# A change to a kernel

A Trainium2 kernel in raw Bass. Each change is traced through the code before it is run; then its result is given, and at the end why.

## The inputs

From the reference program:

~~~python
D_MODEL = 1024
BATCH = 1
SEQ = 256
DEPTH = 2
M_HEADS = 4
M_HEAD_DIM = 256
M_WIDTH = M_HEADS * M_HEAD_DIM
M_CHUNK = 128
CONV_WIDTH = 5
ATT_SLOTS = 8
ATT_HEAD_DIM = 64
ATT_PATTERNS = ((128, 1), (512, 4), (2048, 16))
N_PATTERNS = 3
ATT_HEADS = ATT_SLOTS * N_PATTERNS
ATT_WIDTH = ATT_HEADS * ATT_HEAD_DIM
ATT_OUT = ATT_SLOTS * ATT_HEAD_DIM
D_FF = -(-8 * D_MODEL // (3 * 256)) * 256
DN_ALPHA = (2 * DEPTH) ** 0.25
DN_BETA = (8 * DEPTH) ** -0.25
LN_EPS = 1e-5
NEG = -1e30
IN_SECTIONS = (2 * M_WIDTH, M_WIDTH, M_WIDTH, 4 * M_HEADS, 3 * ATT_WIDTH, 2 * D_MODEL)
N_IN = sum(IN_SECTIONS)
CTX_LEN = 256
GRID_W = 64
N_MIXERS = 4
MLP_HIDDEN = 4 * D_MODEL
N_MOD = 6
NORM_EPS = 1e-6
NEG_INF = -1e30
ATTN_HEADS = 16
ATTN_KV_HEADS = 4
ATTN_GROUP = ATTN_HEADS // ATTN_KV_HEADS
HEAD_DIM = D_MODEL // ATTN_HEADS
WINDOW = 128
ATTN_BLOCK = 128
ROPE_BASE = 10000.0
ROPE_AXIS_DIM = HEAD_DIM // 2
ROPE_FREQS = ROPE_AXIS_DIM // 2
GLA_HEADS = 4
GLA_VAL_DIM = D_MODEL
def setup_inputs(seed=0):
    out = dict(first_inputs(seed))
    for name, value in second_inputs(seed + 1).items():
        if name != "x":
            out[name + "_2"] = value
    return out
def setup_inputs(seed=0):
    import zlib
    import numpy as np
    out = dict(_drawn_inputs(seed))
    spreads = {}
    factors = {'conv_w': 5.326,
     'conv_b': 58.199,
     'gn_w': 8.0,
     'b_ada': 5.21,
     'g_pre_mix_2': 4.575,
     'g_post_mix_2': 6.206,
     'g_pre_mlp_2': 6.005,
     'g_post_mlp_2': 6.824,
     'attn_sink_2': 8.0,
     'gla_gate_bias_2': 3.632,
     'gla_g_norm_2': 40.021}
    for name, (base, spread) in spreads.items():
        noise = np.random.default_rng([zlib.crc32(name.encode()), seed]).standard_normal(out[name].shape)
        drawn = base * np.exp(spread * noise) if base else spread * noise
        out[name] = jnp.asarray(drawn.astype(out[name].dtype))
    for name, factor in factors.items():
        out[name] = (out[name] * factor).astype(out[name].dtype)
    return out
~~~

## The kernel

This version passes the check below. Parts that the changes do not touch are left out, as marked.

~~~python
import concourse.bass as bass
import concourse.mybir as mybir
import numpy as np
from contextlib import ExitStack
F32 = mybir.dt.float32
ALU = mybir.AluOpType
ACT = mybir.ActivationFunctionType
AX = mybir.AxisListType
P = 128
D = 1024
KD = D // P
T = 256
NT = T // P
DEPTH = 2
PW = 512
LN_EPS = 1e-5
# ... lines 17 to 20 left out
M_WIDTH = M_HEADS * M_DIM
# ... lines 22 to 59 left out
    for half in range(2):
# ... lines 61 to 102 left out
def first_constants():
    i = np.arange(P)
    ident = np.eye(P)
# ... lines 106 to 114 left out
    for tt in range(NT):
        rows = tc[tt * P:tt * P + P]
        for g, (win, dil) in enumerate(PATTERNS):
            cols = np.arange(T) if g == 0 else rows
# ... lines 119 to 126 left out
    at, out = 0, {}
# ... lines 128 to 133 left out
M, ARENA = memory([("RING", RING * KH * PW), ("ADAW", ADA_SLOTS * 2 * CK), ("JUNK", CK), ("CROW", 3 * CK),
# ... lines 135 to 142 left out
STAGES = [*(f"layer {l}" for l in range(DEPTH)), "attn", "gla"]
def minis(n):
    return [(h, s) for h in range(M_HEADS) for s, lag in ((3, 5), (2, 4), (1, 3), (0, 1)) if n == 2 * h + lag]
class Progress:
    phase = ""
    def __init__(self, engine, marks):
        self.engine, self.marks, self.count, self.phase_now = engine, marks, 0, ""
    def step(self, name=None):
        self.count += 1
        if name is not None:
            self.marks[Progress.phase, self.engine, name] = self.count
        return 1
    def drained(self, key):
        if key is None:
            return self.step()
        self.marks[Progress.phase, "drainer", key] = self.engine
        return self.step(key + " drained")
    def at(self, name):
        return self.marks.get((Progress.phase, self.engine, name), 1)
    def start(self, phase):
        self.over()
        Progress.phase, self.count, self.phase_now = phase, 0, phase
# ... lines 165 to 167 left out
    def of(self, phase, name):
        return self.marks.get((phase, self.engine, name), 1)
def program(nc, a, out, marks):
    with ExitStack() as ctx:
        def sem(name):
            return ctx.enter_context(nc.semaphore(name))
        arena = ctx.enter_context(nc.sbuf_tensor("arena", [P, ARENA], F32))
        banks = [ctx.enter_context(nc.psum_tensor(f"bank{i}", [P, 512], F32)) for i in range(8)]
        pe_of, act_of, dve_of = ({s: sem(f"{e}_done {s}") for s in STAGES} for e in ("pe", "act", "dve"))
# ... lines 177 to 185 left out
        params_in, prev_in = sem("params_in"), sem("prev_in")
        small_in, par2_in = sem("small_in"), sem("par2_in")
        PE, AC, DV = (Progress(n, marks) for n in ("pe", "act", "dve"))
# ... lines 189 to 200 left out
        ident, ones, upper, lower = (cst[:, P * i:P * i + P] for i in range(4))
# ... lines 202 to 206 left out
        colA, colB, colT = (area(M["COLS"] + KD * i, KD) for i in range(3))
        grow = area(M["GROW"], 2, D)
        H = area(M["H"], NT, D)
# ... lines 210 to 216 left out
        stats = area(M["STAT"], 24)
        mv = area(M["STAT"] + 24, NT, 2)
        rstd = area(M["STAT"] + 28, NT)
        UT = area(M["UT"], KD, T)
# ... lines 221 to 225 left out
        VM = area(M["VM"], NT, M_WIDTH)
# ... lines 227 to 231 left out
        SC = [area(M["QK"] + NT * PW * i, NT, PW) for i in range(2)]
# ... lines 233 to 241 left out
        var, newton = area(M["GATE"] + 240, NT), area(M["GATE"] + 242, NT)
# ... lines 243 to 320 left out
        def settled(engine, stage):
            engine.wait_ge(pe_of[stage], PE.of(stage, "end"))
            engine.wait_ge(act_of[stage], AC.of(stage, "end"))
            engine.wait_ge(dve_of[stage], DV.of(stage, "end"))
        def norm_places(tag):
            return aux({"attn": G0 + 12288, "gla": G0, "attn mlp": M2["UT2"], "gla mlp": M2["UT2"]}[tag])
        def tile(key):
            return banks[marks.get((Progress.phase, "bank", key), 0)]
# ... lines 329 to 344 stand in the diff
                else:
                    ins = nc.tensor.matmul(out, lhsT, rhs, start=start, stop=stop)
                if done:
                    ins.then_inc(pe_done, PE.step(done + " full"))
                elif st["free"]:
                    ins.then_inc(panels_free, st["free"])
                    st["free"] = 0
            def panel(k=KD):
                w = []
                for h in range(0, k, KH):
                    n = st["panel"]
                    st["panel"] += 1
                    pe.wait_ge(panel_in[n % RING], 16 * (n // RING + 1))
                    w += [ring[:, n % RING, i, :] for i in range(min(KH, k - h))]
                return w
            def wide():
                n = st["panel"]
                st["panel"] += 1
                pe.wait_ge(panel_in[n % RING], 16 * (n // RING + 1))
# ... lines 364 to 375 stand in the diff
                    for i in range(k):
                        mm(ps[:, j * T:j * T + T], w[i][:, cols + (2 * n + j) * P:cols + (2 * n + j + 1) * P], x[:, i, :],
                           start=(i == 0), stop=(i == k - 1), done=key if j == 1 and i == k - 1 else None)
            def token_tile(key, w, tt, x, k=KD):
                ps = open_tile(key)
# ... lines 381 to 383 left out
            def transposes(tag):
                for i in range(4):
                    key = f"{tag} {i}"
                    ps = open_tile(key)
# ... lines 388 to 397 stand in the diff
            def pe_mini(h, s):
                if s == 0:
                    pe.wait_ge(dve_done, DV.at(f"diag {h}"))
                    ps = open_tile(f"A {h}")
                    mm(ps[:, :], ones, diag[:, :, :].rearrange("p a b -> p (a b)"), done=f"A {h}")
                    pe.wait_ge(act_done, AC.at("silu 7"))
                    ps = open_tile(f"S {h}")
# ... lines 405 to 414 left out
                elif s == 2:
                    pe.wait_ge(act_done, AC.at(f"PTT {h} drained"))
                    if h == 0:
                        for n in range(4):
                            pe.wait_ge(act_done, AC.at(f"VM {n} drained"))
# ... lines 420 to 424 left out
                else:
                    pe.wait_ge(dve_done, DV.at(f"hn {h}"))
                    ps = open_tile(f"HT {h}")
                    for j in range(4):
                        mm(ps[:, j * P:j * P + P], hn[:, j % 2, (j // 2) * P:(j // 2) * P + P], ident, t=True,
# ... lines 430 to 432 left out
            for l in range(DEPTH):
                PE.start(f"layer {l}")
# ... lines 435 to 467 stand in the diff
                for tt in range(NT):
                    for i in range(KD):
                        mm(ps[:, tt * 16:tt * 16 + 16], UT[:, i, tt * P:tt * P + P], w_gate[:, i, :],
                           start=(i == 0), stop=(i == KD - 1), done="G" if tt == 1 and i == KD - 1 else None)
                for p in range(4):
                    w = panel()
                    for n in range(2):
                        feature_tiles(f"QK {2 * p + n}", w, n, UT)
# ... lines 476 to 503 left out
                def scores(u):
# ... lines 505 to 507 left out
                    for tt in range(NT):
                        keys = [f"SC {2 * u + e} {tt}" for e in range(2)]
                        tiles = [open_tile(k) for k in keys]
# ... lines 511 to 574 left out
                for p in range(2):
                    for name in ("GA", "GB", "WA", "WB")[2 * (p == 0):]:
# ... lines 577 to 582 left out
                        for n in range(2):
                            x, k = {"WA": (SIG, KD), "WB": (OAT, A_OUT // P)}.get(name, (UT, KD))
                            feature_tiles(f"{name} {2 * p + n}", w, n, x, k)
                        release(w)
                pe.wait_ge(dve_done, DV.at("mix 3"))
                for p in range(2):
                    w = panel()
# ... lines 590 to 601 stand in the diff
                        w3 = w3 or panel()
                        feature_tiles(f"W3 {j}", w3, n, UT)
                        j += 1
                    release(w1 + w3)
                gate_row("g2", adac[:, 5, :])
                for p in range(2):
                    keys = [f"W2 {p} {tt}" for tt in range(NT)]
                    tiles = [open_tile(k) for k in keys]
                    for kg in range(3):
                        kn = min(KD, FFT - KD * kg)
                        w = panel(kn)
                        if kg == 0 and p == 0:
                            pe.wait_ge(dve_done, DV.at("W3 10 drained"))
# ... lines 615 to 621 left out
                pe.sem_inc(panels_free, st["free"])
                st["free"] = 0
            def normed_transposes(tag, dg, tiles_):
                per = 4 // tiles_
                for j in range(KD // per):
                    key = f"{tag} {j}"
                    ps = open_tile(key)
                    for e in range(per):
                        for tt in range(tiles_):
                            pe.wait_ge(dve_done, DV.at(f"dg {tag} {tt}"))
                            ft = per * j + e
# ... lines 633 to 640 left out
            def mlp(tag, tiles_, extra):
                wide = tiles_ * P
# ... lines 643 to 658 left out
                for p in range(2):
                    keys = [f"{tag} out {p} {tt}" for tt in range(tiles_)]
                    tiles = [open_tile(k) for k in keys]
                    for kg in range(MT // KD):
                        w = panel()
                        if p == 0 and kg == 0:
                            pe.wait_ge(act_done, AC.at(f"{tag} hidden"))
                        for tt in range(tiles_):
                            for i in range(KD):
                                k = KD * kg + i
                                mm(tiles[tt][:, :PW], hid[:, k, tt * P:tt * P + P], w[i], start=(k == 0),
                                   stop=(k == MT - 1), done=keys[tt] if k == MT - 1 else None)
                        release(w)
# ... lines 672 to 678 stand in the diff
            pe.wait_ge(par2_in, 32)
            def rotated(m):
                key = f"R {m}"
# ... lines 682 to 684 left out
                ps = open_tile(key)
# ... lines 686 to 721 left out
            for i in range(HEADS + 2):
# ... lines 723 to 735 left out
                if i >= 2:
# ... lines 737 to 739 left out
                    if n == 0:
                        for j in range(2):
                            pe.wait_ge(act_done, AC.at(f"V {j} drained"))
# ... lines 743 to 767 left out
            def attn_extra(j):
                if j == 16:
                    gate_row("g2", adac[:, 5, :])
                    gate_row("g2x", adacx[:, 5, :])
            mlp("mlp", 4, attn_extra)
# ... lines 773 to 779 stand in the diff
            def gz_(h):
                for d in range(2):
                    key = f"Z {h} {d}"
                    ps = open_tile(key)
# ... lines 784 to 786 left out
            for p in range(2):
                w = panel()
# ... lines 789 to 887 left out
        def _(act):
            def func(out, x, f, **kw):
                return nc.scalar.activation(out, x, f, **kw)
            def drain(key, out, f=ACT.Copy):
                return nc.scalar.activation(out, tile(key)[:, :out.free_size()], f)
            def modulated(tag, i):
                act.wait_ge(pe_done, PE.at(f"{tag} {i} full"))
                ps = tile(f"{tag} {i}")
                for j in range(2):
                    ft = 2 * i + j
                    func(UT[:, ft, :], ps[:, j * T:j * T + T], ACT.Identity, scale=colA[:, ft:ft + 1],
                        bias=colB[:, ft:ft + 1]).then_inc(
                        act_done, AC.drained(f"{tag} {i}" if j else None))
            def gate_row(key, x):
                for half in range(2):
# ... lines 903 to 908 stand in the diff
            def act_mini(h, s):
                if s == 0:
                    act.wait_ge(dve_done, DV.at(f"negmax {h}"))
                    for j in range(4):
                        func(Am[:, j // 2, j % 2, :], Am[:, j // 2, j % 2, :], ACT.Exp, bias=small[:, 1, j:j + 1]).then_inc(
                            act_done, AC.step())
                    func(small[:, 3, :], small[:, 2, :], ACT.Exp, scale=-1.0).then_inc(act_done, AC.step(f"exp {h}"))
                elif s == 1:
# ... lines 917 to 921 left out
                elif s == 2:
                    root(f"head {h}")
            def layer_params(l):
                act.dma_start(area(par, NPAR), a["params"][l]).then_inc(params_in, 16)
                if l:
                    act.dma_start(rows[:, :, :].rearrange("p a b -> p (a b)"),
                                  a["ln_prev"][l].partition_broadcast(P)).then_inc(prev_in, 16)
            layer_params(0)
            for l in range(DEPTH):
# ... lines 931 to 938 stand in the diff
                    root("x")
                    for i in range(1, 4):
                        act.wait_ge(pe_done, PE.at(f"T {i} full"))
                        drain(f"T {i}", UT[:, 2 * i:2 * i + 2, :].rearrange("p a b -> p (a b)")).then_inc(
                            act_done, AC.drained(f"T {i}"))
# ... lines 944 to 952 stand in the diff
                        drain(f"O {nj}", SIG[:, 2 * nj:2 * nj + 2, :].rearrange("p a b -> p (a b)"), ACT.Sigmoid).then_inc(
                            act_done, AC.drained(f"O {nj}"))
                    else:
# ... lines 956 to 958 left out
                        act.wait_ge(pe_done, PE.at(f"VM {n} full"))
                        drain(f"VM {n}", VM[:, n % 2, PW * (n // 2):PW * (n // 2) + PW]).then_inc(
                            act_done, AC.drained(f"VM {n}"))
# ... lines 962 to 966 left out
                func(gw[:, 1, :], gw[:, 0, :], ACT.Exp, scale=-1.0).then_inc(act_done, AC.step())
                act.wait_ge(act_done, AC.count)
                func(gw[:, 2, :], gw[:, 1, :], ACT.Ln, bias=1.0).then_inc(act_done, AC.step("softplus"))
# ... lines 970 to 994 left out
                def exponentials_of(u):
                    for n in (2 * u, 2 * u + 1):
                        act.wait_ge(dve_done, DV.at(f"slot negmax {n}"))
                        for tt in range(NT):
                            func(SC[n % 2][:, tt, :], SC[n % 2][:, tt, :], ACT.Exp, scale=A_DIM ** -0.5,
                                bias=att[:, n % 2, 1, tt:tt + 1], accum_out=att[:, n % 2, 2, tt:tt + 1]).then_inc(
# ... lines 1001 to 1041 left out
                turned(3)
                values(3)
                for b in range(2):
# ... lines 1045 to 1057 stand in the diff
                        act.wait_ge(dve_done, DV.at(f"W3 {j - 4} drained"))
# ... lines 1059 to 1065 stand in the diff
                act.wait_ge(pe_done, PE.at(f"{tag} {half} {tt} full"))
                ps = tile(f"{tag} {half} {tt}")
                act.wait_ge(act_done, AC.count)
                func(norm_places(at)[3][:, :PW], ps[:, :PW], ACT.Square, accum_out=ssq[:, half, tt:tt + 1]).then_inc(
                    act_done, AC.step())
            def x_root(tag, at, tt):
# ... lines 1072 to 1075 left out
                func(roots[:, 1, tt:tt + 1], xsq[:, tt:tt + 1], ACT.Sqrt, scale=1.0 / D, bias=RMS_EPS).then_inc(
                    act_done, AC.step(f"{tag} x root {tt}"))
            def norm_roots(tag, at, tiles_, after):
# ... lines 1079 to 1081 left out
                func(aux1[:, :tiles_], ssq[:, 0, :tiles_], ACT.Identity, scale=1.0 / D, bias=RMS_EPS).then_inc(act_done, AC.step())
                for tt in range(tiles_):
                    squares(tag, at, tt, 1)
                    act.wait_ge(act_done, AC.count)
                    func(roots[:, 0, tt:tt + 1], ssq[:, 1, tt:tt + 1], ACT.Sqrt, scale=1.0 / D, bias=aux1[:, tt:tt + 1]).then_inc(
# ... lines 1087 to 1090 left out
            def modulated2(tag, j, tiles_, sec):
                act.wait_ge(pe_done, PE.at(f"{tag} {j} full"))
                ps = tile(f"{tag} {j}")
                if tiles_ == 4:
                    for x, sh in ((0, adac), (1, adacx)):
                        func(UT2[:, j, x * T:x * T + T], ps[:, x * T:x * T + T], ACT.Identity, scale=colX[:, x, j:j + 1],
                            bias=sh[:, sec, j:j + 1]).then_inc(
                            act_done, AC.drained(f"{tag} {j}" if x else None))
                else:
                    for e in range(2):
                        ft = 2 * j + e
                        func(UT2[:, ft, :T], ps[:, e * T:e * T + T], ACT.Identity, scale=colX[:, 0, ft:ft + 1],
                            bias=adac[:, sec, ft:ft + 1]).then_inc(
# ... lines 1104 to 1144 left out
            for i in range(HEADS + 2):
# ... lines 1146 to 1152 left out
                if i < HEADS:
# ... lines 1154 to 1163 left out
                    for tt in range(2):
                        func(con[:, tt, :], ps[:, tt * T:tt * T + T], ACT.Exp, scale=HD ** -0.5,
                            bias=st_[:, 1, 2 + tt:3 + tt], accum_out=st_[:, 2, 2 + tt:3 + tt]).then_inc(
# ... lines 1167 to 1276 left out
        def _(dve):
            V = nc.vector
            st = {"ada": 0}
            def tt_(out, x, y, op):
                return V.tensor_tensor(out, x, y, op)
            def ts(out, x, s1, s2, op0, op1=None):
                return V.tensor_scalar(out, x, s1, s2, op0, op1) if op1 is not None else V.tensor_scalar(out, x, s1, None, op0)
# ... lines 1284 to 1303 left out
            def columns(tag, sec, at=None):
                c = slice(0, KD) if at is None else slice(2 * at, 2 * at + 2)
                g = ln_cols[:, 0 if tag == "T" else 2, c]
                b = ln_cols[:, 1 if tag == "T" else 3, c]
                dve.wait_ge(dve_done, DV.count)
                ts(colT[:, c], adac[:, sec + 1, c], 1.0, None, ALU.add).then_inc(dve_done, DV.step())
                dve.wait_ge(dve_done, DV.count)
                tt_(colA[:, c], colT[:, c], g, ALU.mult).then_inc(dve_done, DV.step())
                tt_(colB[:, c], colT[:, c], b, ALU.mult).then_inc(dve_done, DV.step())
                dve.wait_ge(dve_done, DV.count)
                tt_(colB[:, c], colB[:, c], adac[:, sec, c], ALU.add).then_inc(
                    dve_done, DV.step(f"cols {tag}" if at is None else f"cols {tag} {at}"))
            def modulated(tag, i):
                dve.wait_ge(pe_done, PE.at(f"{tag} {i} full"))
                ps = tile(f"{tag} {i}")
                for j in range(2):
                    ft = 2 * i + j
# ... lines 1321 to 1327 stand in the diff
                for tt in range(NT):
                    tt_(H[:, tt, :], H[:, tt, :], rows[:, 1, :], ALU.add).then_inc(
                        dve_done, DV.step(f"h {tag}" if tt else None))
            def moments(tt):
                for half in range(2):
                    o = 12 * tt + 6 * half
                    V.bn_stats(stats[:, o:o + 6], H[:, tt, PW * half:PW * half + PW]).then_inc(dve_done, DV.step())
            def reciprocal_root(r, root, v, t):
                V.reciprocal(r, root).then_inc(dve_done, DV.step())
                dve.wait_ge(dve_done, DV.count)
                tt_(t, r, r, ALU.mult).then_inc(dve_done, DV.step())
                dve.wait_ge(dve_done, DV.count)
# ... lines 1340 to 1345 stand in the diff
                    V.bn_aggr(mv[:, tt, :], stats[:, 12 * tt:12 * tt + 12]).then_inc(
                        dve_done, DV.step(name + " moments" if tt else None))
                dve.wait_ge(dve_done, DV.count)
                ts(var, mv[:, :, 1], LN_EPS, None, ALU.add).then_inc(dve_done, DV.step())
                dve.wait_ge(act_done, AC.at(name + " root"))
                dve.wait_ge(dve_done, DV.count)
                reciprocal_root(rstd[:, :], rstd[:, :], var, newton)
                dve.wait_ge(dve_done, DV.count)
                for tt in range(NT):
                    ts(H[:, tt, :], H[:, tt, :], mv[:, tt, 0:1], rstd[:, tt:tt + 1], ALU.subtract, ALU.mult).then_inc(
                        dve_done, DV.step(name if tt else None))
            def residual(key, tt, half, g):
# ... lines 1358 to 1362 left out
                tt_(lnt[:, n % 2, :], ps[:, :], grow[:, g, PW * half:PW * half + PW], ALU.mult).then_inc(
# ... lines 1364 to 1366 left out
                stt(x, x, ALPHA, lnt[:, n % 2, :], ALU.mult, ALU.add).then_inc(dve_done, DV.step())
                dve.wait_ge(dve_done, DV.count)
                V.bn_stats(stats[:, 12 * tt + 6 * half:12 * tt + 6 * half + 6], x).then_inc(dve_done, DV.step())
            def make_diag(h):
                if h:
                    dve.wait_ge(pe_done, PE.at(f"A {h - 1} full"))
                for j in range(4):
                    ts(diag[:, j, :], ident, aB[:, 0, j // 2, j % 2, h:h + 1], None, ALU.mult).then_inc(
                        dve_done, DV.step(f"diag {h}" if j == 3 else None))
            def dve_mini(h, s):
# ... lines 1377 to 1413 left out
                elif s == 2:
                    dve.wait_ge(pe_done, PE.at(f"HV {h} full"))
                    ps = tile(f"HV {h}")
                    for tt in range(NT):
                        V.bn_stats(stats[:, 6 * tt:6 * tt + 6], ps[:, tt * T:tt * T + T]).then_inc(dve_done, DV.step())
                    dve.wait_ge(dve_done, DV.count)
                    for tt in range(NT):
                        V.bn_aggr(mv[:, tt, :], stats[:, 6 * tt:6 * tt + 6]).then_inc(
                            dve_done, DV.step(f"head {h} moments" if tt else None))
                    dve.wait_ge(dve_done, DV.count)
                    ts(var, mv[:, :, 1], LN_EPS, None, ALU.add).then_inc(dve_done, DV.step())
                    dve.wait_ge(act_done, AC.at(f"head {h} root"))
# ... lines 1426 to 1433 left out
                elif s == 3:
                    dve.wait_ge(pe_done, PE.at(f"HT {h} full"))
                    ps = tile(f"HT {h}")
                    dve.wait_ge(act_done, AC.at("O 3 drained"))
                    for ft in range(2):
                        x = SIG[:, 2 * h + ft, :]
                        stt(x, ps[:, ft * T:ft * T + T], gn_w[:, 2 * h + ft:2 * h + ft + 1], x, ALU.mult, ALU.mult).then_inc(
                            dve_done, DV.drained(f"HT {h}" if ft else None))
                    if h == M_HEADS - 1:
                        marks[Progress.phase, "dve", "y_m"] = DV.count
            def gate(key):
                marks[Progress.phase, "dve", key] = DV.count
            dve.sem_inc(ada_free, ADA_SLOTS)
            def ada_turn(q, conds, cols=(0, 1)):
                n = st["ada"]
                st["ada"] += cols[-1] == 1
                ada(q, n, conds, cols)
            for l in range(DEPTH):
# ... lines 1452 to 1459 stand in the diff
                    tt_(crow[:, 0, :D], crow[:, 0, :D], csig[0], ALU.mult).then_inc(dve_done, DV.step())
                    dve.wait_ge(x_in, 16)
                    for tt in range(NT):
                        moments(tt)
                    normalise("x")
                    for i in range(4):
# ... lines 1466 to 1471 left out
                        if i == 0:
                            dve.wait_ge(params_in, 16)
                        columns("T", 0, i)
                        if i:
                            dve.wait_ge(act_done, AC.at(f"T {i} drained"))
                            dve.wait_ge(dve_done, DV.count)
                            for ft in (2 * i, 2 * i + 1):
# ... lines 1479 to 1490 stand in the diff
                    ada_turn(q, [("ada", 0)])
                    if q == 11:
# ... lines 1493 to 1496 left out
                for tt in range(NT):
                    tt_(gz[:, tt, :], ps[:, tt * 16:tt * 16 + 16], bg_row, ALU.add).then_inc(
# ... lines 1499 to 1503 left out
                stt(gw[:, 3, :], z, 0.0, gw[:, 2, :], ALU.min, ALU.subtract).then_inc(dve_done, DV.step("lf"))
                for n in range(8):
# ... lines 1506 to 1511 left out
                    for j in range(2):
                        ts(cb[j], ps[:, j * T:j * T + T], w[j][:, 2:3], conv_b[:, 2 * n + j:2 * n + j + 1], ALU.mult,
                            ALU.add).then_inc(
                            dve_done, DV.step())
                    for tap in (0, 1, 3, 4):
# ... lines 1517 to 1519 left out
                        for j in range(2):
                            stt(cb[j][:, lo:hi], ps[:, j * T + lo + d:j * T + hi + d], w[j][:, tap:tap + 1], cb[j][:, lo:hi],
                                ALU.mult, ALU.add).then_inc(
# ... lines 1523 to 1545 left out
                for u in range(SLOTS // 2):
                    for n in (2 * u, 2 * u + 1):
# ... lines 1548 to 1550 left out
                        for tt in range(NT):
                            dve.wait_ge(pe_done, PE.at(f"SC {n} {tt} full"))
                            stt(x[:, tt, :], dist[:, tt, :], float(SLOPES[0, n]) * A_DIM ** 0.5, tile(f"SC {n} {tt}")[:, :],
                                ALU.mult, ALU.add).then_inc(
                                dve_done, DV.drained(f"SC {n} {tt}"))
                        dve.wait_ge(dve_done, DV.count)
                        V.reduce_max(att[:, n % 2, 0, :], x[:, :, :], AX.X).then_inc(dve_done, DV.step())
                        dve.wait_ge(dve_done, DV.count)
                        ts(att[:, n % 2, 1, :], att[:, n % 2, 0, :], -A_DIM ** -0.5, None, ALU.mult).then_inc(
                            dve_done, DV.step(f"slot negmax {n}"))
                    for n in (2 * u, 2 * u + 1):
                        dve.wait_ge(act_done, AC.at(f"slot exp {n}"))
                        V.reciprocal(att[:, n % 2, 3, :], att[:, n % 2, 2, :]).then_inc(dve_done, DV.step())
                        dve.wait_ge(dve_done, DV.count)
                        for tt in range(NT):
                            ts(SC[n % 2][:, tt, :], SC[n % 2][:, tt, :], att[:, n % 2, 3, tt:tt + 1], None, ALU.mult).then_inc(
                                dve_done, DV.step(f"probs {n}" if tt else None))
                for p in range(2):
# ... lines 1569 to 1575 left out
                    for n in range(2):
# ... lines 1577 to 1579 left out
                        dve.wait_ge(act_done, AC.at(f"GB {j} drained"))
                        x = MIX[:, 2 * j:2 * j + 2, :].rearrange("p a b -> p (a b)")
                        tt_(sg[:, 2 * n + 1, :], ps[:, :], sg[:, 2 * n + 1, :], ALU.mult).then_inc(
# ... lines 1583 to 1596 stand in the diff
                    dve.wait_ge(pe_done, PE.at(f"W3 {j} full"))
                    ps = tile(f"W3 {j}")
                    dve.wait_ge(act_done, AC.at(f"W1 {j} drained"))
                    tt_(GT[:, 2 * j:2 * j + 2, :].rearrange("p a b -> p (a b)"), ps[:, :], sg[:, j % 4, :], ALU.mult).then_inc(
                        dve_done, DV.drained(f"W3 {j}"))
                    if j < 4:
                        ada_turn(turns[j], [("ada", 0)])
                        if j == 3:
# ... lines 1605 to 1615 stand in the diff
                dve.wait_ge(dve_done, DV.count)
                for x in range(2 if both else 1):
                    tt_(colX[:, x, :], colX[:, x, :], gains[:, which, :], ALU.mult).then_inc(
                        dve_done, DV.step(f"colX {tag}" if x == both else None))
                dve.wait_ge(dve_done, DV.count)
            def modulated2(tag, j, tiles_, sec):
                dve.wait_ge(pe_done, PE.at(f"{tag} {j} full"))
                ps = tile(f"{tag} {j}")
                if tiles_ == 4:
                    for x, sh in ((0, adac), (1, adacx)):
                        ts(UT2[:, j, x * T:x * T + T], ps[:, x * T:x * T + T], colX[:, x, j:j + 1], sh[:, sec, j:j + 1],
                            ALU.mult, ALU.add).then_inc(
                            dve_done, DV.drained(f"{tag} {j}" if x else None))
                else:
                    for e in range(2):
                        ft = 2 * j + e
                        ts(UT2[:, ft, :T], ps[:, e * T:e * T + T], colX[:, 0, ft:ft + 1], adac[:, sec, ft:ft + 1], ALU.mult,
                            ALU.add).then_inc(
                            dve_done, DV.drained(f"{tag} {j}" if e else None))
            def diagonal(tag, dg, tt, n=1):
                dve.wait_ge(act_done, AC.at(f"{tag} x root {tt + n - 1}"))
                ts(mean_sq[:, :n], xsq[:, tt:tt + n], 1.0 / D, RMS_EPS, ALU.mult, ALU.add).then_inc(dve_done, DV.step())
# ... lines 1638 to 1640 left out
                for i in range(tt, tt + n):
                    ts(dg[:, i, :], ident, rst[:, 1, i:i + 1], None, ALU.mult).then_inc(dve_done, DV.step(f"dg {tag} {i}"))
            def post(tag, at, tiles_, rows_used, rows_sem, n, after=None, dg=None):
# ... lines 1644 to 1648 left out
                for tt in range(tiles_):
                    dve.wait_ge(act_done, AC.at(f"{tag} root {tt}"))
# ... lines 1651 to 1903 left out
def host_layout(inputs):
    def tiles(v):
# ... lines 1906 to 1954 left out
def kernel(**inputs):
# ... lines 1956 to 1958 left out
    marks = {}
# ... lines 1960 to 1966 left out
~~~

## The check

Each version is built for the chip and then run in the instruction-level simulator with its race detector on. The run must end, and the outputs must be finite and agree with the reference within bounds. A version can fail by a data race, a semaphore race, a deadlock, NaN or inf, wrong values, a read of memory that it has not written, or a refusal by the build. The simulator fills memory that was never written with NaN and refuses most reads of bytes that still belong to an earlier tile.

## Change 1, to the kernel above

~~~diff
--- before.py
+++ after.py
@@ -329,16 +329,17 @@
         block = ctx.enter_context(nc.Block())
         @block.tensor
         def _(pe):
-            st = {"n": 0, "panel": 0, "free": 0}
+            st = {"next": 0, "tenant": {}, "held": set(), "panel": 0, "free": 0}
             def open_tile(key):
-                n = st["n"]
-                st["n"] += 1
-                marks[Progress.phase, "tenant", n] = key
-                marks[Progress.phase, "bank", key] = n % 8
-                if n >= 8:
-                    old = marks[Progress.phase, "tenant", n - 8]
-                    drained(old)
-                return banks[n % 8]
+                b = st["next"]
+                while b in st["held"]:
+                    b = (b + 1) % 8
+                st["next"] = (b + 1) % 8
+                if b in st["tenant"]:
+                    drained(*st["tenant"][b])
+                st["tenant"][b] = key, Progress.phase
+                marks[Progress.phase, "bank", key] = b
+                return banks[b]
             def mm(out, lhsT, rhs, start=True, stop=True, done=None, t=False):
                 if t:
                     ins = nc.tensor.transpose(out, lhsT, rhs)
@@ -364,12 +365,13 @@
                 return ring[:, n % RING, :, :].rearrange("p a b -> p (a b)")
             def release(w):
                 st["free"] += -(-len(w) // KH)
-            def drained(key):
-                who = marks.get((Progress.phase, "drainer", key))
+            def drained(key, stage=None):
+                stage = stage or Progress.phase
+                who = marks.get((stage, "drainer", key))
                 if who == "act":
-                    pe.wait_ge(act_done, AC.at(key + " drained"))
+                    pe.wait_ge(act_of[stage], AC.of(stage, key + " drained"))
                 if who == "dve":
-                    pe.wait_ge(dve_done, DV.at(key + " drained"))
+                    pe.wait_ge(dve_of[stage], DV.of(stage, key + " drained"))
             def feature_tiles(key, w, n, x, k=KD, cols=0):
                 ps = open_tile(key)
                 for j in range(2):
@@ -388,10 +390,29 @@
                     for j in range(4):
                         ft, tt = 2 * i + j // 2, j % 2
                         mm(ps[:, j * P:j * P + P], H[:, tt, ft * P:ft * P + P], ident, t=True, done=key if j == 3 else None)
-            def gate_row(key, cols):
+            def tile_transposes(tag, tt):
+                for h in range(2):
+                    key = f"{tag} {tt} {h}"
+                    ps = open_tile(key)
+                    for e in range(4):
+                        ft = 4 * h + e
+                        mm(ps[:, e * P:e * P + P], H[:, tt, ft * P:ft * P + P], ident, t=True, done=key if e == 3 else None)
+            def half_tiles(keys, ws, n, tt, tiles):
+                for key, w in zip(keys, ws):
+                    if tt == 0:
+                        tiles[key] = open_tile(key)
+                    ps = tiles[key]
+                    for j in range(2):
+                        for i in range(KD):
+                            if i % 4 == 0 and j == 0:
+                                drained(f"U {tt} {i // 4}")
+                            mm(ps[:, j * T + tt * P:j * T + tt * P + P], w[i][:, (2 * n + j) * P:(2 * n + j + 1) * P],
+                               UT[:, i, tt * P:tt * P + P], start=(i == 0), stop=(i == KD - 1),
+                               done=key if tt and j == 1 and i == KD - 1 else None)
+            def gate_row(key, cols, stage=None):
                 for half in range(2):
                     ps = open_tile(f"{key} {half}")
-                    pe.wait_ge(dve_done, DV.at(key))
+                    pe.wait_ge(dve_of[stage or Progress.phase], DV.of(stage or Progress.phase, "next " + key if stage else key))
                     for j in range(4):
                         col = cols[:, 4 * half + j:4 * half + j + 1]
                         mm(ps[:, j * P:j * P + P], col.to_broadcast([P, P]), ident, done=f"{key} {half}" if j == 3 else None)
@@ -435,33 +456,49 @@
                 stage = f"layer {l}"
                 pe_done, act_done, dve_done = pe_of[stage], act_of[stage], dve_of[stage]
                 if l:
-                    settled(pe, f"layer {l - 1}")
-                st.update(n=0)
+                    pe.wait_ge(dve_of[f"layer {l - 1}"], DV.of(f"layer {l - 1}", "ln2 0"))
+                    tile_transposes("T", 0)
+                o_keys, v_keys = [f"O {i}" for i in range(4)], [f"VM {i}" for i in range(4)]
+                tiles, wides = {}, {}
+                def values_of(k, n):
+                    if k == 0:
+                        tiles[v_keys[n]] = open_tile(v_keys[n])
+                    tt = n % 2
+                    mm(tiles[v_keys[n]][:, :], UT[:, k, tt * P:tt * P + P], wides[k][:, PW * (n // 2):PW * (n // 2) + PW],
+                       start=(k == 0), stop=(k == KD - 1), done=v_keys[n] if k == KD - 1 else None)
                 if l == 0:
                     pe.wait_ge(dve_done, DV.at("x"))
-                transposes("T")
-                o_keys, v_keys = [f"O {i}" for i in range(4)], [f"VM {i}" for i in range(4)]
-                tiles = []
+                    transposes("T")
+                else:
+                    for k in range(4):
+                        wides[k] = wide()
+                        if k == 0:
+                            drained("T 0 0")
+                        for n in (0, 2):
+                            values_of(k, n)
+                    pe.wait_ge(dve_of[f"layer {l - 1}"], DV.of(f"layer {l - 1}", "ln2 1"))
+                    tile_transposes("T", 1)
                 for k in range(KD):
-                    w = wide()
-                    if k % 2 == 0 and (l or k == 0):
-                        drained(f"T {k // 2}")
-                    elif k % 2 == 0:
+                    if k not in wides:
+                        wides[k] = wide()
+                    if l and k % 4 == 0:
+                        drained(f"T 1 {k // 4}")
+                        drained(f"T 0 {k // 4}")
+                    elif l == 0 and k == 0:
+                        drained("T 0")
+                    elif l == 0 and k % 2 == 0:
                         pe.wait_ge(dve_done, DV.at(f"mod {k // 2}"))
                     for n in range(4):
                         if k == 0:
-                            tiles.append(open_tile(o_keys[n]))
+                            tiles[o_keys[n]] = open_tile(o_keys[n])
                         for j in range(2):
                             c = M_WIDTH + (2 * n + j) * P
-                            mm(tiles[n][:, j * T:j * T + T], w[:, c:c + P], UT[:, k, :], start=(k == 0 and j == 0),
-                               stop=(k == KD - 1 and j == 1),
+                            mm(tiles[o_keys[n]][:, j * T:j * T + T], wides[k][:, c:c + P], UT[:, k, :],
+                               start=(k == 0 and j == 0), stop=(k == KD - 1 and j == 1),
                                done=o_keys[n] if j and k == KD - 1 else None)
                     for n in range(4):
-                        if k == 0:
-                            tiles.append(open_tile(v_keys[n]))
-                        tt = n % 2
-                        mm(tiles[4 + n][:, :], UT[:, k, tt * P:tt * P + P], w[:, PW * (n // 2):PW * (n // 2) + PW],
-                           start=(k == 0), stop=(k == KD - 1), done=v_keys[n] if k == KD - 1 else None)
+                        if l == 0 or k >= 4 or n % 2:
+                            values_of(k, n)
                     st["free"] += 1
                 ps = open_tile("G")
                 pe.wait_ge(params_in, l * 32 + 16)
@@ -590,12 +627,18 @@
                     for tt in range(NT):
                         token_tile(f"WO {p} {tt}", w, tt, MIX)
                     release(w)
-                pe.wait_ge(dve_done, DV.at("ln1"))
-                transposes("U")
-                for i in range(4):
-                    drained(f"U {i}")
-                j = 0
-                for p in range(6):
+                pe.wait_ge(dve_done, DV.at("ln1 0"))
+                tile_transposes("U", 0)
+                w1, w3, tiles = panel(), panel(), {}
+                half_tiles(("W1 0", "W3 0"), (w1, w3), 0, 0, tiles)
+                pe.wait_ge(dve_done, DV.at("ln1 1"))
+                tile_transposes("U", 1)
+                half_tiles(("W1 0", "W3 0"), (w1, w3), 0, 1, tiles)
+                feature_tiles("W1 1", w1, 1, UT)
+                feature_tiles("W3 1", w3, 1, UT)
+                release(w1 + w3)
+                j = 2
+                for p in range(1, 6):
                     w1, w3 = panel(), None
                     for n in range(2 if p < 5 else 1):
                         feature_tiles(f"W1 {j}", w1, n, UT)
@@ -672,7 +715,6 @@
             PE.start("attn")
             pe_done, act_done, dve_done = pe_of["attn"], act_of["attn"], dve_of["attn"]
             settled(pe, f"layer {DEPTH - 1}")
-            st.update(n=0)
             normed_transposes("X", norm_places("attn")[1], 4)
             for j in range(8):
                 drained(f"X {j}")
@@ -773,7 +815,6 @@
             PE.start("gla")
             pe_done, act_done, dve_done = pe_of["gla"], act_of["gla"], dve_of["gla"]
             settled(pe, "attn")
-            st.update(n=0)
             normed_transposes("X", dg_next, 4)
             for j in range(8):
                 drained(f"X {j}")
@@ -903,6 +944,17 @@
                     act.wait_ge(pe_done, PE.at(f"{key} {half} full"))
                     drain(f"{key} {half}", grow[:, x, PW * half:PW * half + PW]).then_inc(
                         act_done, AC.drained(f"{key} {half}"))
+            def tile_modulated(tag, tt, hs):
+                for h in hs:
+                    act.wait_ge(pe_done, PE.at(f"{tag} {tt} {h} full"))
+                    ps = tile(f"{tag} {tt} {h}")
+                    for e in range(4):
+                        ft = 4 * h + e
+                        func(UT[:, ft, tt * P:tt * P + P], ps[:, e * P:e * P + P], ACT.Identity, scale=colA[:, ft:ft + 1],
+                            bias=colB[:, ft:ft + 1]).then_inc(act_done, AC.drained(f"{tag} {tt} {h}" if e == 3 else None))
+            def root_of(name, tt):
+                act.wait_ge(dve_done, DV.at(f"{name} moments {tt}"))
+                func(rstd[:, tt:tt + 1], mv[:, tt, 1:2], ACT.Sqrt, bias=LN_EPS).then_inc(act_done, AC.step(f"{name} root {tt}"))
             def root(name):
                 act.wait_ge(dve_done, DV.at(name + " moments"))
                 func(rstd[:, :], mv[:, :, 1], ACT.Sqrt, bias=LN_EPS).then_inc(act_done, AC.step(name + " root"))
@@ -931,8 +983,6 @@
                 AC.start(f"layer {l}")
                 stage = f"layer {l}"
                 pe_done, act_done, dve_done = pe_of[stage], act_of[stage], dve_of[stage]
-                if l:
-                    settled(act, f"layer {l - 1}")
                 if l == 0:
                     act.wait_ge(c_in[0], 16)
                     func(csig[0], crow[:, 0, :D], ACT.Sigmoid).then_inc(act_done, AC.step("sigmoid 0"))
@@ -944,9 +994,10 @@
                     act.wait_ge(dve_done, DV.at("cols T 0"))
                     modulated("T", 0)
                 else:
-                    act.wait_ge(dve_done, DV.at("cols T"))
-                    for i in (0, 2):
-                        modulated("T", i)
+                    act.wait_ge(dve_of[f"layer {l - 1}"], DV.of(f"layer {l - 1}", "cols T"))
+                    tile_modulated("T", 0, (0, 1))
+                    act.wait_ge(dve_of[f"layer {l - 1}"], DV.of(f"layer {l - 1}", "ln2 1"))
+                    tile_modulated("T", 1, (0,))
                 for nj in range(8):
                     if nj < 4:
                         act.wait_ge(pe_done, PE.at(f"O {nj} full"))
@@ -1045,13 +1096,14 @@
                     for n in range(2, 4):
                         act.wait_ge(dve_done, DV.at(f"mix {n - 2}"))
                         opened(b, n)
-                root("ln1")
+                root_of("ln1", 0)
                 act.wait_ge(dve_done, DV.at("cols U"))
-                for i in (0, 2):
-                    modulated("U", i)
+                tile_modulated("U", 0, (0, 1))
+                root_of("ln1", 1)
+                tile_modulated("U", 1, (0,))
                 act.wait_ge(dve_done, DV.at("h U"))
                 layer_params(l + 1)
-                act.wait_ge(dve_done, DV.at("ln1"))
+                act.wait_ge(dve_done, DV.at("ln1 1"))
                 act.dma_start(ctx_early, a["ctx"].rearrange("(t p) n -> p t n", p=P)).then_inc(params_in, 16)
                 for j in range(FFT // 2):
                     if j >= 4:
@@ -1059,7 +1111,8 @@
                     act.wait_ge(pe_done, PE.at(f"W1 {j} full"))
                     drain(f"W1 {j}", sg[:, j % 4, :], ACT.Silu).then_inc(act_done, AC.drained(f"W1 {j}"))
                 gate_row("g2", 1)
-                root("ln2")
+                for tt in range(NT):
+                    root_of("ln2", tt)
             def flat(x):
                 return x.rearrange("p a b -> p (a b)")
             def squares(tag, at, tt, half):
@@ -1321,7 +1374,7 @@
                     ts(UT[:, ft, :], ps[:, j * T:j * T + T], colA[:, ft:ft + 1], colB[:, ft:ft + 1], ALU.mult, ALU.add).then_inc(
                         dve_done, DV.drained(f"{tag} {i}" if j else None))
             def affine(tag):
-                dve.wait_ge(pe_done, PE.at(f"{tag} 3 full"))
+                dve.wait_ge(pe_done, PE.at(f"{tag} 1 1 full"))
                 for tt in range(NT):
                     tt_(H[:, tt, :], H[:, tt, :], rows[:, 0, :], ALU.mult).then_inc(dve_done, DV.step())
                 dve.wait_ge(dve_done, DV.count)
@@ -1340,6 +1393,26 @@
                 stt(t, t, -0.5, v, ALU.mult, ALU.mult).then_inc(dve_done, DV.step())
                 dve.wait_ge(dve_done, DV.count)
                 stt(r, t, 1.5, r, ALU.add, ALU.mult).then_inc(dve_done, DV.step())
+            def normalise_tile(name, tt):
+                c = slice(tt, tt + 1)
+                dve.wait_ge(dve_done, DV.count)
+                V.bn_aggr(mv[:, tt, :], stats[:, 12 * tt:12 * tt + 12]).then_inc(dve_done, DV.step(f"{name} moments {tt}"))
+                dve.wait_ge(dve_done, DV.count)
+                ts(var[:, c], mv[:, tt, 1:2], LN_EPS, None, ALU.add).then_inc(dve_done, DV.step())
+                dve.wait_ge(act_done, AC.at(f"{name} root {tt}"))
+                dve.wait_ge(dve_done, DV.count)
+                reciprocal_root(rstd[:, c], rstd[:, c], var[:, c], newton[:, c])
+                dve.wait_ge(dve_done, DV.count)
+                ts(H[:, tt, :], H[:, tt, :], mv[:, tt, 0:1], rstd[:, c], ALU.subtract, ALU.mult).then_inc(
+                    dve_done, DV.step(f"{name} {tt}"))
+            def tile_modulated(tag, tt, hs):
+                for h in hs:
+                    dve.wait_ge(pe_done, PE.at(f"{tag} {tt} {h} full"))
+                    ps = tile(f"{tag} {tt} {h}")
+                    for e in range(4):
+                        ft = 4 * h + e
+                        ts(UT[:, ft, tt * P:tt * P + P], ps[:, e * P:e * P + P], colA[:, ft:ft + 1], colB[:, ft:ft + 1],
+                           ALU.mult, ALU.add).then_inc(dve_done, DV.drained(f"{tag} {tt} {h}" if e == 3 else None))
             def normalise(name):
                 dve.wait_ge(dve_done, DV.count)
                 for tt in range(NT):
@@ -1452,8 +1525,6 @@
                 DV.start(f"layer {l}")
                 stage = f"layer {l}"
                 pe_done, act_done, dve_done = pe_of[stage], act_of[stage], dve_of[stage]
-                if l:
-                    settled(dve, f"layer {l - 1}")
                 turns = list(ADA_LATER)
                 if l == 0:
                     dve.wait_ge(act_done, AC.at("sigmoid 0"))
@@ -1479,12 +1550,7 @@
                                 ts(UT[:, ft, :], UT[:, ft, :], colA[:, ft:ft + 1], colB[:, ft:ft + 1], ALU.mult,
                                    ALU.add).then_inc(dve_done, DV.step(f"mod {i}"))
                 else:
-                    dve.wait_ge(params_in, l * 32 + 16)
-                    columns("T", 0)
-                    for i in (1, 3):
-                        if i == 1:
-                            dve.wait_ge(dve_done, DV.count)
-                        modulated("T", i)
+                    tile_modulated("T", 1, (1,))
                     dve.wait_ge(prev_in, l * 16)
                     affine("T")
                 for q in turns[:ADA_EARLY[l]]:
@@ -1583,14 +1649,13 @@
                             dve_done, DV.drained(f"WB {j}"))
                         dve.wait_ge(dve_done, DV.count)
                         tt_(x, x, sg[:, 2 * n + 1, :], ALU.add).then_inc(dve_done, DV.step(f"mix {j}"))
+                columns("U", 3)
                 for half in range(2):
                     for tt in range(NT):
                         residual(f"WO {half} {tt}", tt, half, 0)
-                normalise("ln1")
-                columns("U", 3)
-                dve.wait_ge(dve_done, DV.count)
-                for i in (1, 3):
-                    modulated("U", i)
+                        if half:
+                            normalise_tile("ln1", tt)
+                tile_modulated("U", 1, (1,))
                 dve.wait_ge(rows2_in, 16 * (l + 1))
                 affine("U")
                 for j in range(FFT // 2):
@@ -1605,11 +1670,15 @@
                             gate("g2")
                     for q in {3: (0,), 4: (1,), 5: (2,), 6: (3,), 7: (4,), 8: (5,), 9: (6,), 10: (7,)}.get(j, ()):
                         ada_turn(q, [("next", 0)] if l + 1 < DEPTH else [("next", 1), ("nextx", 2)])
+                if l < DEPTH - 1:
+                    dve.wait_ge(params_in, l * 32 + 48)
+                    columns("T", 0)
                 dve.wait_ge(act_done, AC.at("g2 1 drained"))
                 for half in range(2):
                     for tt in range(NT):
                         residual(f"W2 {half} {tt}", tt, half, 1)
-                normalise("ln2")
+                        if half:
+                            normalise_tile("ln2", tt)
             def gain_columns(tag, which, sec, both):
                 for x in range(2 if both else 1):
                     ts(colX[:, x, :], (adacx if x else adac)[:, sec + 1, :], 1.0, None, ALU.add).then_inc(dve_done, DV.step())
~~~

### Trace

1. The hunks, in order.
   - `open_tile`: a running `st["next"]` modulo 8, a `tenant` dict that lasts across phases, and a new `held` set. `drained` takes a stage and waits on that stage's semaphore.
   - New PE helpers: `tile_transposes` (2 banks per token tile) and `half_tiles`. `gate_row` gains an optional stage.
   - PE layer start: `settled` goes for l = 1. `T 0` is transposed after `ln2 0`, VM 0 and VM 2 get k = 0..3 early, then come `T 1` and the k loop.
   - PE, U part: `U 0`, half of W1 0 and W3 0, `U 1`, the other halves, then feature tiles for n = 1; j starts at 2.
   - attn and gla: `st.update(n=0)` removed.
   - ACT: `tile_modulated`, `root_of`, no `settled`, tile-wise T and U, `ln1 1` replaces `ln1`, `root_of("ln2", tt)`.
   - DVE: `affine` waits for `{tag} 1 1 full`; new `normalise_tile` and `tile_modulated`; no `settled`; `columns("U", 3)` moved earlier; `columns("T", 0)` moved to the end of layer 0.

2. The new allocator. It takes `b = st["next"]`, skips banks in `st["held"]`, sets next to b+1 mod 8, and calls `drained(*st["tenant"][b])` if the bank has a tenant. Who adds to `held`? The set is created in this diff, as `"held": set()`. The only other use in the diff is `while b in st["held"]`. Unchanged lines come from a version whose `st` had no such key, so no left-out line can add to it. The set is always empty and the allocator is a plain rotation over 8 banks. Reuse of a bank therefore waits for the drain of the tile opened 8 calls earlier.

3. Does the tenant tuple match the call? `st["tenant"][b] = key, Progress.phase` unpacks into `drained(key, stage)`, which reads `marks.get((stage, "drainer", key))`, written by `Progress.drained` in the same form. The wait is then on `act_of[stage]` or `dve_of[stage]` at the count of `key + " drained"`. Names and semaphores agree, so the wait is real once marks are filled.

4. Layer 0 by hand. `transposes("T")` opens T 0..T 3, banks b..b+3. At k = 0, O 0..3 take b+4..b+7. VM 0..3 then take b..b+3 and wait for T 0..T 3 to be drained. In layer 0 those drains need only the transposes, which were issued earlier, and DVE or ACT work. T 2 and T 3 are already full, so these waits can be met. G then takes b+4 and waits for `O 0 drained`; O 0 was finished at k = 7. Twelve tiles pass through eight banks here, but only eight of them are accumulating at once. This start closes.

5. Layer 1 by hand, first opened bank called b (the starting value does not matter, as all is relative modulo 8).
   - `tile_transposes("T", 0)`: T 0 0 → b, T 0 1 → b+1.
   - Early loop, k = 0: `for n in (0, 2): values_of(k, n)` opens VM 0 → b+2 and VM 2 → b+3. k = 1..3 accumulate there with `start=(k == 0)`, `stop=(k == KD - 1)`, so the groups stay open.
   - `tile_transposes("T", 1)`: T 1 0 → b+4, T 1 1 → b+5.
   - Main loop, k = 0: O 0 → b+6, O 1 → b+7, O 2 → b+8 = b, O 3 → b+9 = b+1. The last two wait for `T 0 0 drained` and `T 0 1 drained`, which ACT does in `tile_modulated("T", 0, (0, 1))`.
   - Next, `if l == 0 or k >= 4 or n % 2: values_of(k, n)` with k = 0 admits n = 1 and n = 3. `values_of(0, 1)` calls `open_tile("VM 1")`, whose bank is b+10 = b+2.

6. Whose bank is b+2? The tenant is `("VM 0", "layer 1")`. Is VM 0 finished by then? Its last matmul comes from `if ... k >= 4` at k = 7, where `done=v_keys[n] if k == KD - 1` puts the increment for `VM 0 full`. At k = 0 of the main loop that matmul is still ahead on the same PE stream. So VM 0 is an open accumulator holding k = 0..3.

7. What does the allocator do with it? `drained("VM 0", "layer 1")` finds the drainer. ACT contains `drain(f"VM {n}", VM[...]).then_inc(act_done, AC.drained(f"VM {n}"))`, so the drainer is "act" and PE issues `pe.wait_ge(act_of["layer 1"], AC.of("layer 1", "VM 0 drained"))`. ACT reaches that drain only after `act.wait_ge(pe_done, PE.at(f"VM {n} full"))`, and that count is given by PE's k = 7 matmul of VM 0, which stands after the waiting PE instruction. PE waits on ACT and ACT waits on PE. ACT in fact stands earlier still, at `O 0 full`, which also comes from k = 7.

8. Could `VM 0 drained` be counted low, so the wait passes? `AC.of` falls back to 1 only when the mark is absent. The passing kernel relies on the same marks for its drains, and `AC.drained` records this key with the ACT count of layer 1, which lies after the T drains and the O drains. `AC.start` resets the count per phase and each stage has its own semaphore, so no earlier increments fill it. The wait cannot be met before the drain itself.

9. Could the ring stop it earlier? Layer 1 holds wides 0..3 without releasing, and `RING` is in left-out lines. If it is under 4 the PE would also stall there; that would be the same kind of failure.

10. The remaining places, briefly. The U part opens U 0 0, U 0 1, W1 0, W3 0, U 1 0, U 1 1, W1 1, W3 1: exactly eight, so no open tile is re-let. In `half_tiles`, each `start` clears the has_written bits over the bank but leaves the data, as the Trainium skill's PSUM page states; the column groups run one after another, so closed sums survive. Legal.

11. `columns("T", 0)` at the end of layer 0 waits `params_in` for 48, which is `layer_params(0)`, `layer_params(1)` and the `ctx_early` load: 16 each, all issued before. The old wait at l = 1 was also 1·32+16 = 48. Its `cols T` mark is now in layer 0, and ACT asks for it there. The `tile_modulated` on DVE for T 1 h = 1 runs on the engine that wrote colA and colB, with many instructions and waits between. No fault is met there.

12. Weighing. The certain fault is the re-letting of VM 0's bank to VM 1 while VM 0 is unfinished: twelve tiles on eight banks with two accumulators opened early and nothing put into `held`. It depends on no schedule, since PE's stream is in order and the cycle is in the semaphores. Layer 0 should run and layer 1 should stop at k = 0. The forecast is a hang in layer 1.

Verdict before the run: it deadlocks (chance of passing: 3 in 100).

### Result

The version deadlocked.

~~~text
DeadlockException: Deadlock detected!
simulate(): machine quiescent with 56 timeline(s) still parked — deadlock:
  core 0 I-11264: parked on SemWait { wait: SyncWait { sync_type: semaphore, id: 121, ant_name: Some("panels_free"), wait_mode: sem_ge_imm, wait_value: Some(96), wait_reg: None }, receive_overhead_ns: 0 }
  core 0 I-11689: parked on SemWait { wait: SyncWait { sync_type: semaphore, id: 132, ant_name: Some("ada_free"), wait_mode: sem_ge_imm, wait_value: Some(35), wait_reg: None }, receive_overhead_ns: 8 }
  core 0 I-1921: parked on SemWait { wait: SyncWait { sync_type: semaphore, id: 105, ant_name: Some("act_done layer 1"), wait_mode: sem_ge_imm, wait_value: Some(17), wait_reg: None }, receive_overhead_ns: 29 }
[cut]
~~~

## Trying a fix

Steps 5 to 7 found it. The parked wait on `act_done layer 1` for 17 is `VM 0 drained`: twelve steps for three T tiles, four for O, then VM 0. VM 0 and VM 2 must enter `held` until their k = 7 matmuls are issued.

~~~diff
--- before.py
+++ after.py
@@ -477,4 +477,5 @@
                         for n in (0, 2):
                             values_of(k, n)
+                            st["held"].add(marks[Progress.phase, "bank", v_keys[n]])
                     pe.wait_ge(dve_of[f"layer {l - 1}"], DV.of(f"layer {l - 1}", "ln2 1"))
                     tile_transposes("T", 1)
@@ -501,4 +502,5 @@
                             values_of(k, n)
                     st["free"] += 1
+                st["held"].clear()
                 ps = open_tile("G")
                 pe.wait_ge(params_in, l * 32 + 16)
~~~

With b+2 and b+3 held, VM 1 and VM 3 take b+4 and b+5, whose tenants T 1 0 and T 1 1 are drained without any k = 7 matmul. Eight accumulators fill eight banks, and G takes the bank of O 0. Later tiles meet VM 2 before VM 1, which should only lengthen a wait. The main risk is a race or stale mark in left-out lines, now that `settled` is gone between the layers. Chance of passing: 77 in 100.

The patched version passed the check.

The pass confirms that holding the two banks removes the cycle, and the risk named for left-out lines did not show in the simulator; the patched version was not run on a chip. The patch cures the fault and keeps the early VM matmuls. It gives up only the plain rotation in layer 1; VM 2's bank is re-let before VM 1's because VM 2 is opened early.

## Why change 1 failed

The rule comes from the code: an accumulator's bank may not be re-let before its last matmul is issued, because its drain waits for that matmul. Before the change, O 0 to O 3 and VM 0 to VM 3 were opened by eight consecutive calls at k = 0, so the plain rotation gave each its own bank. The semaphore cycle would hang a chip too (not run).

The trace in hindsight. The forecast was right. Steps 5 to 7 decided it and hold: the bank count puts VM 1 on VM 0's bank, and the drain awaited lies behind a later PE matmul. Step 9 left open whether `RING` under 4 would stop the PE sooner; the run shows that the PE got past the four early panels. Step 2 inferred from the diff that no left-out line fills `held`, and the stall at VM 0's drain agrees with an empty set. The pass of the patched version settles the checks of steps 10 and 11 for the simulator only.

To carry over. When some accumulators are opened earlier than the rest under a rotating bank allocator, count the opens until each group's last matmul; if the rotation returns to an open group's bank, the wait for its drain stands before the matmul that allows it.
